# A change to a kernel

A Trainium2 kernel in Tile for eight cores. Each change is traced through the code before it is run; then its result is given, and at the end why.

## The inputs

From the reference program:

~~~python
D_MODEL = 1024
BATCH = 1
SEQ = 512
DEPTH = 1
HEAD_DIM = 64
N_ATT_HEADS = 6
N_KV_GROUPS = 2
ATT_WIDTH = N_ATT_HEADS * HEAD_DIM
KV_WIDTH = N_KV_GROUPS * HEAD_DIM
N_IDX_HEADS = 8
IDX_DIM = 32
TOPK_MAX = 256
Q_BLOCK = 128
CONV_CHANNELS = 384
SHORT_CONV_K = 3
N_CROSS_HEADS = 4
CROSS_WIDTH = N_CROSS_HEADS * HEAD_DIM
MEM_LEN = 256
N_BRANCHES = 3
D_FF = 2816
FFN_CONV_K = 3
ROPE_THETA = 500000.0
ROPE_FRACTION = 4
NORM_EPS = 1e-6
PROJ_SIZES = (ATT_WIDTH, KV_WIDTH, KV_WIDTH, N_IDX_HEADS * IDX_DIM, IDX_DIM, N_IDX_HEADS,
              3 * CONV_CHANNELS, CROSS_WIDTH, N_BRANCHES * D_MODEL)
PROJ_WIDTH = sum(PROJ_SIZES)
kernel_name = "hybrid_dsa_shortconv_memxattn_convffn"
_drawn_inputs = setup_float32
def setup_float32(seed: int = 0) -> dict:
    key = jax.random.key(0)
    ks = jax.random.split(key, 20)
    def w(k, shape, fan_in):
        return jax.random.normal(k, shape, jnp.float32) * fan_in ** -0.5
    def gain(k, shape):
        return 1.0 + 0.02 * jax.random.normal(k, shape, jnp.float32)
    return {
        "x": jax.random.normal(ks[0], (BATCH, SEQ, D_MODEL), jnp.float32),
        "mem": jax.random.normal(ks[1], (BATCH, MEM_LEN, D_MODEL), jnp.float32),
        "g_mix": gain(ks[2], (DEPTH, D_MODEL)),
        "w_in": w(ks[3], (DEPTH, D_MODEL, PROJ_WIDTH), D_MODEL),
        "b_gate": 0.02 * jax.random.normal(ks[4], (DEPTH, N_BRANCHES * D_MODEL), jnp.float32),
        "conv_w_short": w(ks[5], (DEPTH, SHORT_CONV_K, CONV_CHANNELS), SHORT_CONV_K),
        "w_att_out": w(ks[6], (DEPTH, ATT_WIDTH, D_MODEL), ATT_WIDTH),
        "w_conv_out": w(ks[7], (DEPTH, CONV_CHANNELS, D_MODEL), CONV_CHANNELS),
        "w_mem_out": w(ks[8], (DEPTH, CROSS_WIDTH, D_MODEL), CROSS_WIDTH),
        "w_o": w(ks[9], (DEPTH, D_MODEL, D_MODEL), D_MODEL),
        "g_mem": gain(ks[10], (DEPTH, D_MODEL)),
        "w_mem_kv": w(ks[11], (DEPTH, D_MODEL, 2 * CROSS_WIDTH), D_MODEL),
        "g_ffn": gain(ks[12], (DEPTH, D_MODEL)),
        "w_up": w(ks[13], (DEPTH, D_MODEL, 2 * D_FF), D_MODEL),
        "conv_w_ffn": w(ks[14], (DEPTH, FFN_CONV_K, 2 * D_FF), FFN_CONV_K),
        "w_down": w(ks[15], (DEPTH, D_FF, D_MODEL), D_FF),
        "g_final": gain(ks[16], (D_MODEL,)),
    }
def setup_float32(seed=0):
    import zlib
    import numpy as np
    out = dict(_drawn_inputs(seed))
    spreads = {}
    factors = {'b_gate': 8.0, 'g_mem': 8.0, 'g_ffn': 4.328, 'g_final': 2.864}
    for name, (base, spread) in spreads.items():
        noise = np.random.default_rng([zlib.crc32(name.encode()), seed]).standard_normal(out[name].shape)
        drawn = base * np.exp(spread * noise) if base else spread * noise
        out[name] = __import__('jax').numpy.asarray(drawn.astype(out[name].dtype))
    for name, factor in factors.items():
        out[name] = (out[name] * factor).astype(out[name].dtype)
    return out
def setup_inputs():
    return {k: jnp.asarray(v).astype(jnp.bfloat16) for k, v in setup_float32(0).items()}
~~~

## The kernel

This version passes the check below. Parts that the changes do not touch are left out, as marked.

~~~python
import ml_dtypes
import numpy as np
import concourse.bass as bass
from concourse import mybir
from concourse.mybir import ActivationFunctionType as F
from concourse.mybir import AluOpType as A
AX = mybir.AxisListType.X
BF = mybir.dt.bfloat16
F32 = mybir.dt.float32
EPS = 1e-6
BIG = 1e30
T8 = 8
ROUNDS = 5
TOPK = 128
THETA = 500000.0
def input_shard_spec():
    ax = ("core_a", "core_b", "hbm")
    return {
        "w_down": (None, ax, None),
        "mem": (None, ax, None),
    }
def _tables():
    p = np.arange(128)
    ident = np.eye(128, dtype=np.float32)
    j16 = (p[:, None] % 16 == p[None, :] % 16).astype(np.float32)
    cb = np.concatenate([ident, -ident * BIG, j16], axis=1)
    pair = (p[:, None] % 32 == p[None, :] % 32).astype(np.float32)
    mtq = np.zeros((128, 16), np.float32)
# ... lines 29 to 40 left out
    mask = np.zeros((8, 128, 128), np.float32)
    rope = np.zeros((8, 64, 48), np.float32)
    fa = (np.float32(THETA) ** (-np.arange(8, dtype=np.float32) / np.float32(8))).astype(np.float32)
    fi = (np.float32(THETA) ** (-np.arange(4, dtype=np.float32) / np.float32(4))).astype(np.float32)
    for c in range(8):
# ... lines 46 to 50 left out
        ai = (pos[:, None] * fi[None, :]).astype(np.float32).astype(np.float64)
        rope[c] = np.concatenate(
            [np.cos(aa), np.cos(aa), -np.sin(aa), np.sin(aa),
             np.cos(ai), np.cos(ai), -np.sin(ai), np.sin(ai)], 1)
    return cb.astype(ml_dtypes.bfloat16), cf, mask.astype(ml_dtypes.bfloat16), rope
def kernel(tc, ins, outs):
    nc = tc.nc
    G = [list(range(8))]
# ... lines 59 to 61 left out
    mask_d = nc.inline_tensor(maskv, name="mask_d")
    rope_d = nc.inline_tensor(ropev, name="rope_d")
    NCF = cfv.shape[1]
    pid = nc.sync.partition_id()
    V, S, P, PE = nc.vector, nc.scalar, nc.gpsimd, nc.tensor
    w_in = ins["w_in"][0]
    NOSYNC = mybir.DependencyInfo(mybir.DependencyClass.NoSync, mybir.DependencyReason.DATA)
    SYNC = mybir.DependencyInfo(mybir.DependencyClass.Sync, mybir.DependencyReason.DATA)
    with tc.sbuf_pool(name="sb", bufs=1) as sb, tc.psum_pool(name="ps", bufs=1) as ps:
        def T(name, shape, dt=BF, tag=None, bufs=1):
            if tag is None:
                return sb.tile(shape, dt, name=name)
            return sb.tile(shape, dt, name=name, tag=tag, bufs=bufs)
        def T5(name, shape):
            return T(name, shape, F32, tag="f512", bufs=5)
        def PS(name, tag, shape=(128, 512), dt=F32):
            bufs = {"S": 3, "a": 2, "g": 2, "t": 1}[tag]
            return ps.tile(list(shape), dt, name=name, tag=tag, bufs=bufs)
        kiT_src, kiT_all = T("kiT_src", [32, 64]), T("kiT_all", [32, 8, 64])
        hsrc, hT_all = T("hsrc", [128, 512]), T("hT_all", [128, 8, 512])
        qkT, kT_all = T("qkT", [128, 4, 4, 16]), T("kT_all", [128, 8, 64])
        kT_src = T("kT_src", [128, 64])
        vq_bf, v_all = T("vq_bf", [128, 384]), T("v_all", [128, 4, 128])
        kmT_src, kmT_all = T("kmT_src", [128, 64]), T("kmT_all", [128, 8, 64])
        vm_src, vm_all = T("vm_src", [32, 256]), T("vm_all", [128, 2, 256])
# ... lines 87 to 89 left out
        h2_all = [T(f"h2_all{i}", [128, 8, 256]) for i in range(2)]
        d_src = [None, None]
        d_all = [T(f"d_all{i}", [128, 8, 256]) for i in range(2)]
        o_src = [T(f"o_src{i}", [128, 256]) for i in range(2)]
        o_all = [T(f"o_all{i}", [128, 2, 4, 256]) for i in range(2)]
        big = []
        def ld(out, in_, lag=3):
            i = nc.sync.dma_start(out=out, in_=in_)
            if len(big) >= lag:
                tc.add_manual_dep(i.ins, big[-lag].ins.name, SYNC, reason="bounded loads in flight")
            big.append(i)
        cb = T("cb", [128, 384])
        S.dma_start(out=cb[:, 0:128], in_=cb_d[:, 0:128])
        w_idx = T("w_idx", [128, 8, 296], tag="wi")
        def ld_idx(eng, h):
            eng.dma_start(out=w_idx[:, 2 * h:2 * h + 2, :],
                          in_=w_in[256 * h:256 * h + 256, 640:936].rearrange("(k p) n -> p k n", p=128))
        ld_idx(S, 0)
        S.preload_act_table(F.Exp)
        vec = T("vec", [32, 128])
        vec2 = T("vec2", [32, 128])
        zt = T("zt", [128, 512])
        V.memset(zt[:], 0.0)
        V.memset(vec[:], 0.0)
        V.memset(vec2[:], 0.0)
        zrow = zt[0:1, :]
        x2 = T("x2", [128, 1024])
        xv = ins["x"][0].rearrange("(b c i) d -> c b i d", b=4, c=8, i=16)
        gmr = T("gmr", [8, 128])
        nc.sync.dma_start(out=gmr[:], in_=ins["g_mix"][0].rearrange("(k p) -> k p", p=128))
        nc.sync.dma_start(out=x2[0:64, :], in_=xv[bass.ds(pid, 1)])
        for h in range(1, 4):
            ld_idx(nc.sync, h)
        rope = T("rope", [64, 48], F32)
        nc.sync.dma_start(out=rope[:], in_=rope_d[bass.ds(pid, 1)])
        cf = T("cf", [128, NCF], F32)
        nc.sync.dma_start(out=cf[:], in_=cf_d[:, :])
        nc.sync.dma_start(out=cb[:, 128:384], in_=cb_d[:, 128:384])
        w_qkv = T("w_qkv", [128, 8, 640])
        for h in range(4):
            ld(w_qkv[:, 2 * h:2 * h + 2, :],
               w_in[256 * h:256 * h + 256, 0:640].rearrange("(k p) n -> p k n", p=128))
        mask = T("mask", [128, 128])
        nc.sync.dma_start(out=mask[:], in_=mask_d[bass.ds(pid, 1)])
        memr = T("memr", [32, 1024])
        nc.sync.dma_start(out=memr[:], in_=ins["mem"][0])
        nc.sync.dma_start(out=vec[8:16, :], in_=ins["g_mem"][0].rearrange("(k p) -> k p", p=128))
        nc.sync.dma_start(out=vec[16:19, :],
                          in_=ins["b_gate"][0].rearrange("(c j p) -> c j p", c=8, p=128)[bass.ds(pid, 1)])
        nc.sync.dma_start(out=vec[19:22, 0:48],
                          in_=ins["conv_w_short"][0].rearrange("t (c p) -> c t p", c=8)[bass.ds(pid, 1)])
        w_g = T("w_g", [128, 8, 384])
        gw = w_in[:, 2344:5416].rearrange("(k p) (c n) -> c p k n", p=128, c=8)
        for h in range(2):
            ld(w_g[:, 4 * h:4 * h + 4, :], gw[bass.ds(pid, 1), :, 4 * h:4 * h + 4, :])
        w_c = T("w_c", [128, 8, 3, 48])
        for k in (1, 2, 0):
            ld(w_c[:, :, k, :], w_in[:, 936 + 384 * k:936 + 384 * k + 384]
               .rearrange("(k p) (c n) -> c p k n", p=128, c=8)[bass.ds(pid, 1)])
        w_mkv = T("w_mkv", [128, 8, 512], tag="wm")
        def ld_mkv(half):
            for h in range(2):
                ld(w_mkv[:, 4 * h:4 * h + 4, 256 * half:256 * half + 256],
                   ins["w_mem_kv"][0][512 * h:512 * h + 512, 256 * half:256 * half + 256]
                   .rearrange("(k p) n -> p k n", p=128))
        ld_mkv(0)
        w_qc = T("w_qc", [128, 8, 256], tag="wqc")
        for h in range(2):
# ... lines 158 to 171 left out
        for h in range(8):
            ld(w_o[:, h, :], ins["w_o"][0][128 * h:128 * h + 128, :], lag=3)
        nc.sync.dma_start(out=vec2[0:8, :], in_=ins["g_ffn"][0].rearrange("(k p) -> k p", p=128))
        for gv in range(2):
            cw = ins["conv_w_ffn"][0][:, gv * 2816:(gv + 1) * 2816].rearrange("t (c n) -> c t n", c=8)
            r0 = 8 + gv * 9
            for j, m in enumerate((128, 128, 96)):
                nc.sync.dma_start(out=vec2[r0 + 3 * j:r0 + 3 * j + 3, 0:m], in_=cw[bass.ds(pid, 1), :, 128 * j:128 * j + m])
        w_up = T("w_up", [128, 8, 2, 352])
        for gv in range(2):
            uv = ins["w_up"][0][:, gv * 2816:(gv + 1) * 2816].rearrange("(k p) (c n) -> c p k n", p=128, c=8)
            for h in range(4):
                ld(w_up[:, 2 * h:2 * h + 2, gv, :], uv[bass.ds(pid, 1), :, 2 * h:2 * h + 2, :], lag=4)
        w_up_last = big[-1]
        w_d = T("w_d", [128, 3, 1024], tag="wm")
        late = []
        for j_, m_ in enumerate((128, 128, 96)):
            late.append(nc.sync.dma_start(out=w_d[0:m_, j_, :], in_=ins["w_down"][0][128 * j_:128 * j_ + m_, :]))
        gfin = T("gfin", [128, 256])
        for q in range(4):
            gl = nc.sync.dma_start(out=gfin[32 * q:32 * q + 32, :],
                              in_=ins["g_final"][256 * q:256 * q + 256].partition_broadcast(32))
            late.append(gl)
        ident, nident = cb[:, 0:128], cb[:, 128:256]
        j16b = cb[:, 256:384]
        j16f, pair, mtq, btg = cf[:, 0:128], cf[:, 128:256], cf[:, 256:272], cf[:, 272:276]
        NT = ROUNDS + 1
# ... lines 199 to 204 left out
        ) as cc:
            sems = list(cc.sems)
            def send(dst, src, **kw):
                s = sems.pop(0)
                n = cc.remote_dma_broadcast_einops(dst, src, remote_sem=s, **kw)
                return s, n, dst
            def recv(h):
                cc.wait_inc(h[0], h[1], acquire=[h[2]])
            order = tc.manual_schedule(engines={mybir.EngineType.PE})
            order.__enter__()
            def warm(n, tag="S"):
                dm = PS("dm", tag)
                for _ in range(n):
                    PE.matmul(dm[:], lhsT=zt[:, 0:128], rhs=zt[:], start=True, stop=True)
            warm(5)
            vps = PS("vps", "t", (128, 64), BF)
            PE.transpose(vps[:, 0:8], gmr[:], ident[0:8, 0:8])
            gmix = T("gmix", [128, 8], F32)
            V.tensor_copy(gmix[:], vps[:, 0:8])
            warm(2)
            nhalf = T("nhalf", [128, 1], F32)
            V.memset(nhalf[:], -0.5)
            def rstd_of(name, mean, p0, p1, eps=True, link=lambda e, i: None):
                r = T(name, [128, 1], F32)
                if eps:
                    ms = T(name + "_ms", [128, 1], F32)
                    link("V", V.tensor_scalar(out=ms[p0:p1], in0=mean, scalar1=EPS, scalar2=None, op0=A.add))
                    mean = ms[p0:p1]
                P.tensor_tensor(out=r[p0:p1], in0=mean, in1=nhalf[p0:p1], op=A.pow)
                return r
            def mean_eps(name, ss_):
                pp = PS(name, "t", (128, 4))
                PE.matmul(pp[:, 0:1], lhsT=pair, rhs=ss_, start=True, stop=True)
                return pp[:, 0:1]
            junk = T("junk", [128, 1024])
            ss = T("ss", [128, 1], F32)
            S.activation(out=junk[0:64], in_=x2[0:64, :], func=F.Square, scale=1.0 / 32, accum_out=ss[0:64])
            rstd = rstd_of("rstd", ss[0:64], 0, 64)
            xps = PS("xps", "a", (128, 8, 64), BF)
            for k in range(8):
                PE.transpose(xps[:, k, :], x2[0:64, k * 128:(k + 1) * 128], ident[0:64, 0:64])
            warm(1)
            xg = T("xg", [128, 8, 64])
            for h in range(2):
                V.tensor_tensor(out=xg[:, 4 * h:4 * h + 4], in0=xps[:, 4 * h:4 * h + 4],
                                in1=gmix[:, 4 * h:4 * h + 4].unsqueeze(2).to_broadcast([128, 4, 64]), op=A.mult)
            pi = PS("pi", "a")
            for k in range(8):
                PE.matmul(pi[0:64, 0:296], lhsT=xg[:, k, :], rhs=w_idx[:, k, :], start=k == 0, stop=k == 7)
            rt = T("rt", [64, 48], F32)
            V.tensor_scalar(out=rt[:], in0=rope[:], scalar1=rstd[0:64, :], scalar2=None, op0=A.mult)
            def do_rope(name, src, nh, half, c, s_, outs_, behind=lambda i: None):
                a = T(name + "_a", [64, nh, 2 * half], F32)
                b = T(name + "_b", [64, nh, 2 * half], F32)
                behind(V.tensor_tensor(out=a[:], in0=src[:, :, 0:2 * half],
                                in1=c.unsqueeze(1).to_broadcast([64, nh, 2 * half]), op=A.mult))
                behind(V.tensor_tensor(out=b[:, :, 0:half], in0=src[:, :, half:2 * half],
                                in1=s_[:, 0:half].unsqueeze(1).to_broadcast([64, nh, half]), op=A.mult))
                behind(V.tensor_tensor(out=b[:, :, half:2 * half], in0=src[:, :, 0:half],
                                in1=s_[:, half:2 * half].unsqueeze(1).to_broadcast([64, nh, half]), op=A.mult))
                for o, sl in outs_:
                    behind(V.tensor_tensor(out=o, in0=sl(a), in1=sl(b), op=A.add))
            qi_bf = T("qi_bf", [64, 9, 32])
            piv = pi[0:64, 0:288].rearrange("p (h d) -> p h d", d=32)
            S.activation(out=qi_bf[:, :, 8:32], in_=piv[:, :, 8:32], func=F.Copy, scale=rstd[0:64, :])
            do_rope("ri", piv, 9, 4, rt[:, 32:40], rt[:, 40:48], [(qi_bf[:, :, 0:8], lambda z: z[:])])
            wi = T("wi", [64, 8], F32)
            V.tensor_scalar(out=wi[:], in0=pi[0:64, 288:296], scalar1=rstd[0:64, :], scalar2=None, op0=A.mult)
            warm(3)
            ips = PS("ips", "a", (32, 9, 64), BF)
            for h in [8] + list(range(8)):
                PE.transpose(ips[:, h, :], qi_bf[:, h, :], ident[0:64, 0:64])
            V.tensor_copy(kiT_src[:], ips[:, 8, :])
            h_ki = send(kiT_all[:], kiT_src[:], repeat="R p f -> S p R f")
            qiT = T("qiT", [32, 4, 8, 16])
            V.tensor_copy(qiT[:].rearrange("p b h i -> p h b i"), ips[:, 0:8, :].rearrange("p h (b i) -> p h b i", b=4))
            wa = T("wa", [64, 8, 16], F32)
            V.tensor_tensor(out=wa[:], in0=mtq[0:64].unsqueeze(1).to_broadcast([64, 8, 16]),
                            in1=wi[:].unsqueeze(2).to_broadcast([64, 8, 16]), op=A.mult)
            wps = PS("wps", "t", (128, 4))
            PE.matmul(wps[:], lhsT=wa[:].rearrange("p a b -> p (a b)"), rhs=btg[0:64, :], start=True, stop=True)
            wcl = T("wcl", [128, 4], F32)
            V.tensor_copy(wcl[:], wps[:])
            wsel = T("wsel", [128, 3, 128])
            for g in (2, 1, 0):
                V.tensor_scalar(out=wsel[:, g, :], in0=j16b, scalar1=wcl[:, g + 1:g + 2], scalar2=None, op0=A.mult)
            jm = {1: j16b}
            for f in (9, 81):
                t_ = T(f"jm{f}", [128, 128])
                V.tensor_scalar(out=t_[:], in0=j16b, scalar1=float(f), scalar2=None, op0=A.mult)
                jm[f] = t_[:]
            def diag(name, r, n, behind=None):
                hi, lo = T(name + "h", [n, n]), T(name + "l", [n, n])
                i1 = V.tensor_scalar(out=hi[:], in0=ident[0:n, 0:n], scalar1=r[0:n, :], scalar2=None, op0=A.mult)
                i2 = V.scalar_tensor_tensor(out=lo[:], in0=ident[0:n, 0:n], scalar=r[0:n, :], in1=hi[:], op0=A.mult,
                                            op1=A.subtract)
                if behind:
                    behind(i1)
                    behind(i2)
                return hi, lo
            dx = diag("dx", rstd, 64)
            hps = PS("hps", "g", (128, 8, 64))
            for k in range(8):
                for e in range(2):
                    PE.matmul(hps[:, k, :], lhsT=x2[0:64, k * 128:(k + 1) * 128], rhs=dx[e][:], start=e == 0, stop=e == 1)
            V.tensor_tensor(out=hsrc[:].rearrange("p (k t) -> p k t", k=8), in0=hps[:],
                            in1=gmix[:].unsqueeze(2).to_broadcast([128, 8, 64]), op=A.mult)
            h_h = send(hT_all[:], hsrc[:], repeat="R p f -> S p R f")
            hv = hT_all[:].rearrange("p r (k t) -> p k r t", k=8)
            hn = hT_all[:].rearrange("p r (k b i) -> p k b r i", k=8, b=4)
            hd = {}
            kn = kT_all[:].rearrange("p r (b i) -> p b r i", b=4)
            pts, prs, dgs = [None] * 4, [None] * 4, [None] * 4
            rstdb = T("rstdb", [128, 1], F32)
            V.tensor_copy(rstdb[64:128, :], rstd[0:64, :])
            waiting = {}
            def defer(name, fn):
                waiting[name] = fn
            def pop(*names):
                for n_ in names or list(waiting):
                    if n_ in waiting:
                        waiting.pop(n_)()
            def qkv():
                pq = PS("pq", "g")
                pv = pq
                for k in range(8):
                    PE.matmul(pq[0:64, :], lhsT=xg[:, k, :], rhs=w_qkv[:, k, 0:512], start=k == 0, stop=k == 7,
                              skip_group_check=True)
                    PE.matmul(pv[64:128, 0:128], lhsT=xg[:, k, :], rhs=w_qkv[:, k, 512:640], start=k == 0, stop=k == 7,
                              skip_group_check=True)
                    if k < 7:
                        yield
                qkp = T("qkp", [64, 4, 2, 64])
                pqv = pq[0:64, :].rearrange("p (h d) -> p h d", d=64)
                def rope():
                    after(S.activation(out=qkp[:, 3, :, 16:64], in_=pqv[:, 6:8, 16:64], func=F.Copy, scale=rstd[0:64, :]), "S")
                    after(S.activation(out=qkp[:, 0:3, :, 16:64], in_=pqv[:, 0:6, 16:64].rearrange("p (g j) d -> p j g d", g=2),
                                 func=F.Copy, scale=rstd[0:64, :]), "S")
                    do_rope("ra", pqv, 8, 8, rt[:, 0:16], rt[:, 16:32],
                                          [(qkp[:, 3, :, 0:16], lambda z: z[:, 6:8, :]),
                                           (qkp[:, 0:3, :, 0:16], lambda z: z[:, 0:6, :].rearrange("p (g j) d -> p j g d", g=2))],
                                          after)
                    after(S.activation(out=vq_bf[64:128, 0:128], in_=pv[64:128, 0:128], func=F.Copy, scale=rstdb[64:128, :]), "S")
                defer("rope", rope)
                yield
                kps = PS("kps", "g", (128, 4, 64), BF)
                for j in (3, 0, 1, 2):
                    PE.transpose(kps[:, j, :], qkp[:, j].rearrange("p g d -> p (g d)"), ident[0:64, 0:64])
                V.tensor_copy(kT_src[:], kps[:, 3, :])
                V.tensor_copy(qkT[:].rearrange("p b j i -> p j b i"), kps[:].rearrange("p j (b i) -> p j b i", b=4))
                hd["v"] = send(v_all[:], vq_bf[64:128, 0:128], repeat="R (b i) f -> S (R i) b f", sizes=dict(b=4, i=16))
                hd["k"] = send(kT_all[:], kT_src[:], repeat="R p f -> S p R f")
                yield
            def last_gate():
                tg = T5("tg2", [128, 512])
                pgs = [PS(f"pg2{e}", "g", (128, 256)) for e in range(2)]
                for e in range(2):
                    sl = slice(256 * e, 256 * e + 256)
                    for k in range(8):
                        PE.matmul(pgs[e][:], lhsT=w_g[:, k, 256:384], rhs=hv[:, k, 4 * e:4 * e + 4], start=k == 0, stop=k == 7,
                                  skip_group_check=True)
                    chain("S", S.activation(out=tg[:, sl], in_=pgs[e][:], func=F.Tanh, scale=0.5, bias=hbg[:, 2:3]))
                    P.tensor_scalar(out=g_src[:, 4 * e:4 * e + 4, 128:192], in0=tg[:, sl].rearrange("p (s t) -> p s t", s=4),
                                    scalar1=0.5, scalar2=0.5, op0=A.mult, op1=A.add)
                hd["g"] = send(g_all[:], g_src[:], rearrange="R p S f -> S p R f")
                yield
            def gates(js):
                for j in js:
                    pg = PS(f"pg{j}", "g")
                    for k in range(8):
                        PE.matmul(pg[:], lhsT=w_g[:, k, 128 * j:128 * j + 128], rhs=hv[:, k], start=k == 0, stop=k == 7)
                        if k < 7:
                            yield
                    tg = T5(f"tg{j}", [128, 512])
                    a_ = S.activation(out=tg[:], in_=pg[:], func=F.Tanh, scale=0.5, bias=hbg[:, j:j + 1])
                    if j:
                        chain("S", a_)
                    P.tensor_scalar(out=g_src[:, :, 64 * j:64 * j + 64], in0=tg[:].rearrange("p (s t) -> p s t", s=8),
                                    scalar1=0.5, scalar2=0.5, op0=A.mult, op1=A.add)
                    yield
            def logits(g):
                w = 128 * (g + 1)
                lg = PS(f"lg{g}", "gaSa"[g])
                for hg in range(2):
                    sl = slice(64 * hg, 64 * hg + 64)
                    PE.matmul(lg[sl, 0:w], lhsT=qkT[sl, g].rearrange("p j i -> p (j i)"), rhs=kn[sl, 0:g + 1],
                              start=True, stop=False, skip_group_check=True)
                if g == 0:
                    PE.matmul(lg[:, 0:128], lhsT=ident, rhs=mask[:], start=False, stop=True, skip_group_check=True)
                lgs[g] = lg
            lgs, mxs = [None] * 4, [None] * 4
            def unselect(g):
                w = 128 * (g + 1)
                nm = T(f"nm{g}", [128, w], tag="rn", bufs=3)
                if g == 3:
                    i_ = V.tensor_scalar(out=nm[:], in0=sc[g][:, 0:w], scalar1=th[:, g - 1, ROUNDS:NT], scalar2=None, op0=A.is_lt)
                else:
                    i_ = V.tensor_scalar(out=nm[:], in0=sc[g][:, 0:w], scalar1=th[:, g - 1, ROUNDS:NT], scalar2=0.0,
                                         op0=A.add, op1=A.is_lt)
                chain("V", i_)
                PE.matmul(lgs[g][:, 0:w], lhsT=nident, rhs=nm[:], start=False, stop=True, skip_group_check=True)
            def rowmax(g, link=True):
                w = 128 * (g + 1)
# ... lines 408 to 414 left out
                sm = T(f"sm{g}", [128, 1], F32)
                e_ = S.activation(out=pr[:], in_=lgs[g][:, 0:w], func=F.Exp, scale=0.125, bias=mx[:], accum_out=sm[:])
                if link:
                    chain("S", e_)
                prs[g], mxs[g] = pr, sm
            def rowdiag(g, link=True):
                i1 = V.reciprocal(out=mxs[g][:], in_=mxs[g][:])
                dg = T(f"dg{g}", [128, 128])
                i2 = V.tensor_scalar(out=dg[:], in0=ident, scalar1=mxs[g][:], scalar2=None, op0=A.mult)
                if link:
                    chain("V", i1)
                    chain("V", i2)
                dgs[g] = dg
            def attend_b(g):
                pt = PS(f"pt{g}", "t" if g == 3 else "S", (128, 4, 128))
                for b in range(g + 1):
                    PE.matmul(pt[:, b, :], lhsT=prs[g][:, 128 * b:128 * b + 128], rhs=dgs[g][:], start=True, stop=True)
                prT = T(f"prT{g}", [128, g + 1, 128])
                if g in (0, 2):
                    chain("V", V.tensor_copy(prT[:], pt[:, 0:g + 1, :]))
                else:
                    chain("S", S.copy(prT[:], pt[:, 0:g + 1, :]))
                pts[g] = prT
            def first_block():
                recv(hd["v"])
                recv(hd["k"])
                logits(0)
                yield
                defer("mx0", lambda: rowmax(0))
                yield
                yield
                logits(3)
                logits(1)
                hd["lg3"] = True
                yield
            def memory_kv():
                ssm = T("ssm", [32, 1], F32)
                sqm = S.activation(out=junk[0:32, :], in_=memr[:], func=F.Square, scale=1.0 / 32, accum_out=ssm[:])
                tc.add_manual_dep(sqm.ins, hd["rlast"].ins.name, NOSYNC, reason="behind the scores")
                rstm = rstd_of("rstm", ssm[:], 0, 32)
                yield
                dm_ = diag("dmem", rstm, 32, lambda i: chain("V", i))
                yield
                mps = PS("mps", "g", (128, 8, 32))
# ... lines 459 to 461 left out
                mT = T("mT", [128, 8, 32])
                V.tensor_tensor(out=mT[:], in0=mps[:], in1=gmem.unsqueeze(2).to_broadcast([128, 8, 32]), op=A.mult)
                yield
                pk = PS("pk", "g", (128, 2, 32))
# ... lines 466 to 481 left out
            def memory_q():
# ... lines 483 to 491 left out
                yield
                defer("qcT", lambda: chain("V", V.tensor_tensor(out=qcT[:, 1], in0=pqc[:], in1=qcT[:, 0], op=A.subtract)))
                yield
            def short_conv():
# ... lines 496 to 504 left out
                V.memset(z[:, 0:2], 0.0)
                defer("z", lambda: chain("V", V.tensor_tensor(out=z[:, 2:514], in0=pc[0:48, :], in1=u_sb[:], op=A.mult)))
                yield
                pcb = PS("pcb", "a", (128, 256))
# ... lines 509 to 530 left out
            def memory_attention():
# ... lines 532 to 542 left out
                chain("V", V.tensor_reduce(out=mm[:], in_=pml[:], axis=AX, op=A.max))
                chain("V", V.tensor_scalar(out=mm[:], in0=mm[:], scalar1=-0.125, scalar2=None, op0=A.mult))
                pmx = T("pmx", [128, 2, 256])
                msum = T("msum", [128, 2], F32)
                for hp in range(2):
                    chain("S", S.activation(out=pmx[:, hp, :], in_=pml[:, hp, :], func=F.Exp, scale=0.125,
                                            bias=mm[:, hp:hp + 1], accum_out=msum[:, hp:hp + 1]))
                    yield
                after(V.reciprocal(out=msum[:], in_=msum[:]))
                mdg = T("mdg", [128, 2, 128])
                for hp in range(2):
                    V.tensor_scalar(out=mdg[:, hp, :], in0=ident, scalar1=msum[:, hp:hp + 1], scalar2=None, op0=A.mult)
                yield
                pmt = PS("pmt", "g", (128, 4, 128))
# ... lines 557 to 572 left out
                chain("V", V.tensor_copy(moT[:], pmo[:]))
# ... lines 574 to 579 left out
            def mem_out():
                pym = PS("pym", "g", (128, 8, 64))
                for d in range(8):
                    for k in range(2):
                        PE.matmul(pym[:, d, :], lhsT=w_mo[:, k, 128 * d:128 * d + 128], rhs=hd["moT"][:, k, :],
                                  start=k == 0, stop=k == 1)
                pyx["m"] = pym
            def conv_out():
                recv(hd["c"])
                pyc = PS("pyc", "g", (128, 8, 64))
                for d in range(8):
                    for r in range(3):
                        PE.matmul(pyc[:, d, :], lhsT=w_co[:, r, 128 * d:128 * d + 128], rhs=c_all[:, r, :],
                                  start=r == 0, stop=r == 2)
                pyx["c"] = pyc
            kv, cv = memory_kv(), short_conv()
            def more(gen, n):
                for _ in range(n):
                    next(gen, None)
            def chained():
                def some(gen, n):
                    for _ in range(n):
                        if next(gen, "end") == "end":
                            return
                        yield
# ... lines 605 to 633 left out
            def fill(n):
                for _ in range(n):
                    next(work, None)
            last = {}
            def chain(eng, i):
                if eng in last:
                    tc.add_manual_dep(i.ins, last[eng].ins.name, NOSYNC, reason="search order")
                last[eng] = i
            def after(i, eng="V"):
                if eng in last:
                    tc.add_manual_dep(i.ins, last[eng].ins.name, NOSYNC, reason="behind the search's ops so far")
# ... lines 645 to 648 left out
            TB = T("TB", [128, 3, NT + 1], F32)
            with tc.high_priority():
# ... lines 651 to 653 left out
                for g in (3, 2, 1):
# ... lines 655 to 661 left out
                    else:
                        rlast = S.activation(out=rel[g][:], in_=xx[g][:, 0:w], func=F.Relu)
                    t0 = w if g < 3 else 0
                    if g < 3:
                        thp[g] = sc[g][:, t0:t0 + NT]
                        PE.matmul(thp[g], lhsT=zrow[:, 0:128], rhs=zrow[:, 0:NT], start=True, stop=False, skip_group_check=True)
                hd["rlast"] = rlast
            fill(2)
            with tc.high_priority():
                for g in (3, 2, 1):
                    w = 128 * (g + 1)
                    PE.matmul(sc[g][:, 0:w], lhsT=wsel[:, g - 1, :], rhs=rel[g][:], start=g == 3, stop=True,
                              skip_group_check=True)
                    if g == 3:
                        thp[g] = PS("thp", "t")[:, 0:NT]
                        PE.matmul(thp[g], lhsT=zrow[:, 0:128], rhs=zrow[:, 0:NT], start=True, stop=False, skip_group_check=True)
                    R_[g] = T(f"R{g}", [128, 1], F32)
                def bracket(g):
                    w = 128 * (g + 1)
                    chain("V", V.tensor_reduce(out=R_[g][:], in_=sc[g][:, 0:w], axis=AX, op=A.max, apply_absolute_value=True))
                    chain("V", V.tensor_scalar(out=TB[:, g - 1, :], in0=tbc[:, g - 1, :], scalar1=R_[g][:], scalar2=None,
                                               op0=A.mult))
            def masked(g):
                w = 128 * (g + 1)
                with tc.high_priority():
                    PE.matmul(sc[g][:, w - 128:w], lhsT=ident, rhs=mask[:], start=False, stop=True, skip_group_check=True)
            th = T("th", [128, 3, NT], F32)
            cnt = T("cnt", [128, 3, ROUNDS], F32)
# ... lines 690 to 692 left out
            VOTE = [(81, 81), (9, 81), (1, 81), (1, 9), (1, 1)]
            def count(g, k):
                with tc.high_priority():
                    w = 128 * (g + 1)
                    cur = TB[:, g - 1, 0:1] if k == 0 else th[:, g - 1, k:k + 1]
                    c = cnt[:, g - 1, k:k + 1]
                    if g == 3:
                        chain("V", V.tensor_scalar(out=jv[:, 0:w], in0=sc[g][:, 0:w], scalar1=cur, scalar2=0.0, op0=A.is_ge,
                                                   op1=A.add, accum_out=c))
                    else:
                        chain("S", S.activation(out=ja[:, 0:w], in_=sc[g][:, 0:w], func=F.Sign, bias=cur, accum_out=c))
            with tc.high_priority():
                bracket(3)
# ... lines 706 to 712 left out
            count(1, 0)
            v1ps = PS("v1ps", "a", (128, 32), BF)
            PE.transpose(v1ps[:], vec[:, :], ident[0:32, 0:32])
            vt = T("vt", [128, 32], F32)
            V.tensor_copy(vt[:], v1ps[:])
# ... lines 718 to 721 left out
            for t in range(3):
                P.tensor_scalar(out=dw[:, t, :], in0=ident[0:48, 0:48], scalar1=wsc[0:48, t:t + 1], scalar2=None, op0=A.mult)
            with tc.high_priority():
                bracket(2)
            fill(2)
            masked(2)
            def vote(g, k):
                with tc.high_priority():
                    c0 = TOPK - 0.5 if g == 3 else 2 * TOPK - 0.5 - 128 * (g + 1)
                    chain("V", V.tensor_scalar(out=bw[:, g - 1, k:k + 1], in0=cnt[:, g - 1, k:k + 1], scalar1=c0,
                                               scalar2=float(VOTE[k][1]), op0=A.is_ge, op1=A.mult))
                    PE.matmul(thp[g][:, k + 1:NT], lhsT=jm[VOTE[k][0]],
                                         rhs=bw[:, g - 1, k:k + 1].to_broadcast([128, NT - 1 - k]),
                                         start=False, stop=k == ROUNDS - 1, skip_group_check=True)
            def step(g, k):
                with tc.high_priority():
                    chain("V", V.scalar_tensor_tensor(out=th[:, g - 1, k + 1:k + 2], in0=thp[g][:, k + 1:k + 2],
                                                      scalar=TB[:, g - 1, NT:NT + 1], in1=TB[:, g - 1, k + 1:k + 2],
                                                      op0=A.mult, op1=A.add))
            if True:
                NF = 3
                for k in range(ROUNDS):
# ... lines 744 to 754 left out
                    vote(2, k)
                    pop({0: "rope"}.get(k, "-"))
                    if k < ROUNDS - 1:
                        fill(NF)
# ... lines 759 to 794 left out
            def weighted(c):
                pao = PS(f"pao{c}", "S", (128, 3, 32))
                for g in (2 * c + 1, 2 * c):
                    for hg in range(2):
                        sl = slice(64 * hg, 64 * hg + 64)
                        for b in range(g + 1):
                            PE.matmul(pao[sl, :, 16 * (g % 2):16 * (g % 2) + 16], lhsT=v_all[:, b, sl],
                                      rhs=pts[g][:, b, 64 * hg:64 * hg + 48], start=b == 0, stop=b == g,
                                      skip_group_check=True)
                chain("V", V.tensor_copy(oT[:, :, 32 * c:32 * c + 32], pao[:]))
            px = [PS(f"px{c}", "S") for c in range(2)]
            mg_a = T("mg_a", [128, 8, 64])
            mg = T("mg", [128, 8, 64])
            def rows(c, lhsT, rhs, first=False):
                for q in range(4):
                    PE.matmul(px[c][32 * q:32 * q + 32, 0:256], lhsT=lhsT, rhs=rhs[:, 256 * q:256 * q + 256],
                              start=first, stop=False, skip_group_check=True)
            def base(c):
                rows(c, ident[0:64, 32 * c:32 * c + 32], x2[0:64, :], True)
            def selected():
                pyx["a"] = []
                for e in range(2):
                    pya = PS(f"pya{e}", "a", (128, 4, 64))
                    for d in range(4):
                        for j in range(3):
                            PE.matmul(pya[:, d, :], lhsT=w_ao[:, j, 512 * e + 128 * d:512 * e + 128 * d + 128],
                                      rhs=oT[:, j, :], start=j == 0, stop=j == 2)
                    pyx["a"].append(pya)
            def add_selected(c):
                ts_ = slice(32 * c, 32 * c + 32)
                for e in range(2):
                    d4 = slice(4 * e, 4 * e + 4)
                    chain("V", V.tensor_tensor(out=mg_a[:, d4, ts_], in0=pyx["a"][e][:, :, ts_], in1=gt[:, d4, ts_], op=A.mult))
                    if c == 0:
                        chain("V", V.tensor_tensor(out=mg[:, d4, ts_], in0=mg_m[:, d4, ts_], in1=mg_a[:, d4, ts_], op=A.add))
                if c:
                    plus(mg, mg_m, mg_a, c)
            def total(c, ks):
                for k in ks:
                    rows(c, mg[:, k, 32 * c:32 * c + 32], w_o[:, k, :])
# ... lines 835 to 838 left out
            def norm_a(c):
                sq2[c] = S.activation(out=junk[:, 0:256], in_=px[c][:, 0:256], func=F.Square, scale=1.0 / 32, accum_out=ss2[:, c:c + 1])
            def norm_b(c):
                rst = rstd_of(f"rst2{c}", mean_eps(f"pp{c}", ss2[:, c:c + 1]), 0, 128, link=chain)
                chain("V", V.tensor_copy(xb[:, c, :], px[c][:, 0:256]))
                V.tensor_scalar(out=dg2[:, c, :], in0=ident, scalar1=rst[:], scalar2=None, op0=A.mult)
            def norm_c(c):
                hp_ = PS(f"hp{c}", "g", (128, 2, 4, 32))
                for e in range(2):
                    PE.matmul(hp_[:, e].rearrange("p q t -> p (q t)"), lhsT=xb[:, c, 128 * e:128 * e + 128], rhs=dg2[:, c, :],
                              start=True, stop=True)
                hop[c] = V.tensor_tensor(out=h2src[c][:].rearrange("p (e q t) -> p e q t", e=2, q=4), in0=hp_[:],
                                in1=gfv.unsqueeze(3).to_broadcast([128, 2, 4, 32]), op=A.mult)
                h_h2[c] = send(h2_all[c][:], h2src[c][:], repeat="R p f -> S p R f")
            with tc.high_priority():
# ... lines 854 to 858 left out
            with tc.high_priority():
                def gated(o, src, j0, c):
                    ts_ = slice(32 * c, 32 * c + 32)
                    chain("V", V.tensor_tensor(out=o[:, :, ts_], in0=src[:, :, ts_], in1=gt[:, j0:j0 + 8, ts_], op=A.mult))
                def plus(o, a, b, c):
                    ts_ = slice(32 * c, 32 * c + 32)
                    chain("V", V.tensor_tensor(out=o[:, :, ts_], in0=a[:, :, ts_], in1=b[:, :, ts_], op=A.add))
# ... lines 866 to 874 left out
            with tc.high_priority():
                total(0, range(8))
            v2ps = PS("v2ps", "g", (128, 32), BF)
            PE.transpose(v2ps[:], vec2[:, :], ident[0:32, 0:32])
            vt2 = T("vt2", [128, 32], F32)
            S.copy(vt2[:], v2ps[:])
# ... lines 881 to 883 left out
            def wf(gv, t, j):
                r = 8 + gv * 9 + 3 * j + t
                return vt2[:, r:r + 1]
# ... lines 887 to 897 left out
            tc.add_manual_dep(pre.ins, sq2[1].ins.name, NOSYNC, reason="behind the last use of the exp set")
# ... lines 899 to 902 left out
            tc.add_manual_dep(w_up_last.ins, hop[0].ins.name, SYNC, reason="behind the exchange of the FFN's input")
            for l_ in late:
                tc.add_manual_dep(l_.ins, hop[1].ins.name, SYNC, reason="behind the exchange of the FFN's input")
            tails = T("tails", [128, 6, 2], F32)
            act = [[], []]
            def up(c):
                recv(h_h2[c])
                v_ = h2_all[c][:].rearrange("p r (e q b i) -> p e q b r i", e=2, q=4, b=2)
                for j, m in enumerate((128, 128, 96)):
# ... lines 912 to 914 left out
                    for gv in range(2):
# ... lines 916 to 921 left out
                        for k in range(8):
                            PE.matmul(p_[0:m, 2:258], lhsT=w_up[:, k, gv, 128 * j:128 * j + m], rhs=v_[:, k % 2, k // 2],
                                      start=k == 0, stop=k == 7, skip_group_check=True)
                        if c == 0:
                          with tc.high_priority():
                            V.tensor_copy(tails[0:m, 2 * j + gv, :], p_[0:m, 256:258])
                        pu.append(p_)
                    c0 = T(f"c0{c}{j}", [128, 256], F32, tag="c0", bufs=3)
                    S.activation(out=c0[0:m, :], in_=pu[0][0:m, 2:258], func=F.Copy, scale=wf(0, 2, j)[0:m])
                    for t in (1, 0):
                        V.scalar_tensor_tensor(out=c0[0:m, :], in0=pu[0][0:m, t:t + 256], scalar=wf(0, t, j)[0:m],
                                               in1=c0[0:m, :], op0=A.mult, op1=A.add)
                    sg = T(f"sg{c}{j}", [128, 256], tag="sg", bufs=3)
                    S.activation(out=sg[0:m, :], in_=c0[0:m, :], func=F.Silu)
                    tp = T(f"tp{c}{j}", [128, 3, 256], tag="tp", bufs=3)
                    for t in (2, 1, 0):
                        S.activation(out=tp[0:m, t, :], in_=pu[1][0:m, t:t + 256], func=F.Copy, scale=wf(1, t, j)[0:m])
                    V.tensor_tensor(out=tp[0:m, 2, :], in0=tp[0:m, 2, :], in1=tp[0:m, 1, :], op=A.add)
                    V.tensor_tensor(out=tp[0:m, 2, :], in0=tp[0:m, 2, :], in1=tp[0:m, 0, :], op=A.add)
# ... lines 941 to 946 left out
            def down(c):
                d_src[c] = T(f"d_src{c}", [128, 8, 256], tag=("wi", "wqc")[c])
                pd = [None] * 4
                def part(i, j):
# ... lines 951 to 953 left out
                    for e in range(2):
                        for q in range(4):
                            PE.matmul(pd[i][32 * q:32 * q + 32, e, :], lhsT=av[0:m, 2 * i + e, :],
                                      rhs=w_d[0:m, j, 256 * q:256 * q + 256], start=j == 0 and e == 0, stop=j == 2,
                                      skip_group_check=True)
                    if j == 2:
                        if i % 2 == 0:
# ... lines 961 to 963 left out
                def last():
                    for e in range(2):
                        p_ = PS(f"pdl{e}", "ta"[e], (128, 256))
                        for j in range(3):
                            av, m = act[c][j]
                            for q in range(4):
                                PE.matmul(p_[32 * q:32 * q + 32, :], lhsT=av[0:m, 6 + e, :],
                                          rhs=w_d[0:m, j, 256 * q:256 * q + 256], start=j == 0, stop=j == 2,
                                          skip_group_check=True)
                        (V.tensor_copy if e else S.copy)(d_src[c][:, 6 + e, :], p_[:])
# ... lines 974 to 984 left out
            def gather(c):
                recv(h_d[c])
                for r in range(8):
                    PE.matmul(px[c][:, 0:256], lhsT=ident, rhs=d_all[c][:, r, :], start=False, stop=r == 7,
                              skip_group_check=True)
# ... lines 990 to 1018 left out
            for c in range(2):
                for b in range(2):
# ... lines 1021 to 1023 left out
                    if b and not c:
                        tc.add_manual_dep(st.ins, o_stt[0].ins.name, SYNC, reason="behind the exchange of the second half")
~~~

## The check

Each version is built for the chip and then run in the instruction-level simulator with its race detector on. The run must end, and the outputs must be finite and agree with the reference within bounds. A version can fail by a data race, a semaphore race, a deadlock, NaN or inf, wrong values, a read of memory that it has not written, or a refusal by the build. The simulator fills memory that was never written with NaN and refuses most reads of bytes that still belong to an earlier tile. Tile gives a tile its slot at its first write; tiles of one tag take their slots in the order in which the code first writes them, while other ready work may be reordered; a deadlock over slots is found when the kernel is built.

## Change 1, to the kernel above

~~~diff
--- before.py
+++ after.py
@@ -120,8 +120,9 @@
         nc.sync.dma_start(out=x2[0:64, :], in_=xv[bass.ds(pid, 1)])
         for h in range(1, 4):
             ld_idx(nc.sync, h)
-        rope = T("rope", [64, 48], F32)
-        nc.sync.dma_start(out=rope[:], in_=rope_d[bass.ds(pid, 1)])
+        rope = T("rope", [128, 48], F32)
+        for e in range(2):
+            nc.sync.dma_start(out=rope[64 * e:64 * e + 64, :], in_=rope_d[bass.ds(pid, 1)])
         cf = T("cf", [128, NCF], F32)
         nc.sync.dma_start(out=cf[:], in_=cf_d[:, :])
         nc.sync.dma_start(out=cb[:, 128:384], in_=cb_d[:, 128:384])
@@ -251,23 +252,23 @@
             pi = PS("pi", "a")
             for k in range(8):
                 PE.matmul(pi[0:64, 0:296], lhsT=xg[:, k, :], rhs=w_idx[:, k, :], start=k == 0, stop=k == 7)
-            rt = T("rt", [64, 48], F32)
-            V.tensor_scalar(out=rt[:], in0=rope[:], scalar1=rstd[0:64, :], scalar2=None, op0=A.mult)
-            def do_rope(name, src, nh, half, c, s_, outs_, behind=lambda i: None):
-                a = T(name + "_a", [64, nh, 2 * half], F32)
-                b = T(name + "_b", [64, nh, 2 * half], F32)
+            rt = T("rt", [128, 48], F32)
+            V.tensor_scalar(out=rt[0:64], in0=rope[0:64], scalar1=rstd[0:64, :], scalar2=None, op0=A.mult)
+            def do_rope(n, name, src, nh, half, c, s_, outs_, behind=lambda i: None):
+                a = T(name + "_a", [n, nh, 2 * half], F32)
+                b = T(name + "_b", [n, nh, 2 * half], F32)
                 behind(V.tensor_tensor(out=a[:], in0=src[:, :, 0:2 * half],
-                                in1=c.unsqueeze(1).to_broadcast([64, nh, 2 * half]), op=A.mult))
+                                in1=c.unsqueeze(1).to_broadcast([n, nh, 2 * half]), op=A.mult))
                 behind(V.tensor_tensor(out=b[:, :, 0:half], in0=src[:, :, half:2 * half],
-                                in1=s_[:, 0:half].unsqueeze(1).to_broadcast([64, nh, half]), op=A.mult))
+                                in1=s_[:, 0:half].unsqueeze(1).to_broadcast([n, nh, half]), op=A.mult))
                 behind(V.tensor_tensor(out=b[:, :, half:2 * half], in0=src[:, :, 0:half],
-                                in1=s_[:, half:2 * half].unsqueeze(1).to_broadcast([64, nh, half]), op=A.mult))
+                                in1=s_[:, half:2 * half].unsqueeze(1).to_broadcast([n, nh, half]), op=A.mult))
                 for o, sl in outs_:
                     behind(V.tensor_tensor(out=o, in0=sl(a), in1=sl(b), op=A.add))
             qi_bf = T("qi_bf", [64, 9, 32])
             piv = pi[0:64, 0:288].rearrange("p (h d) -> p h d", d=32)
             S.activation(out=qi_bf[:, :, 8:32], in_=piv[:, :, 8:32], func=F.Copy, scale=rstd[0:64, :])
-            do_rope("ri", piv, 9, 4, rt[:, 32:40], rt[:, 40:48], [(qi_bf[:, :, 0:8], lambda z: z[:])])
+            do_rope(64, "ri", piv, 9, 4, rt[0:64, 32:40], rt[0:64, 40:48], [(qi_bf[:, :, 0:8], lambda z: z[:])])
             wi = T("wi", [64, 8], F32)
             V.tensor_scalar(out=wi[:], in0=pi[0:64, 288:296], scalar1=rstd[0:64, :], scalar2=None, op0=A.mult)
             warm(3)
@@ -316,7 +317,9 @@
             kn = kT_all[:].rearrange("p r (b i) -> p b r i", b=4)
             pts, prs, dgs = [None] * 4, [None] * 4, [None] * 4
             rstdb = T("rstdb", [128, 1], F32)
-            V.tensor_copy(rstdb[64:128, :], rstd[0:64, :])
+            for e in range(2):
+                V.tensor_copy(rstdb[64 * e:64 * e + 64, :], rstd[0:64, :])
+            V.tensor_scalar(out=rt[64:128, 0:32], in0=rope[64:128, 0:32], scalar1=rstdb[64:128, :], scalar2=None, op0=A.mult)
             waiting = {}
             def defer(name, fn):
                 waiting[name] = fn
@@ -326,32 +329,34 @@
                         waiting.pop(n_)()
             def qkv():
                 pq = PS("pq", "g")
-                pv = pq
                 for k in range(8):
-                    PE.matmul(pq[0:64, :], lhsT=xg[:, k, :], rhs=w_qkv[:, k, 0:512], start=k == 0, stop=k == 7,
+                    wq = w_qkv[:, k, 0:384].rearrange("p (g j d) -> p j g d", g=2, j=3)
+                    PE.matmul(pq[0:64, 0:256], lhsT=xg[:, k, :], rhs=wq[:, 0:2], start=k == 0, stop=k == 7,
                               skip_group_check=True)
-                    PE.matmul(pv[64:128, 0:128], lhsT=xg[:, k, :], rhs=w_qkv[:, k, 512:640], start=k == 0, stop=k == 7,
+                    PE.matmul(pq[64:128, 0:128], lhsT=xg[:, k, :], rhs=wq[:, 2], start=k == 0, stop=k == 7,
+                              skip_group_check=True)
+                    PE.matmul(pq[64:128, 128:384], lhsT=xg[:, k, :], rhs=w_qkv[:, k, 384:640], start=k == 0, stop=k == 7,
                               skip_group_check=True)
                     if k < 7:
                         yield
-                qkp = T("qkp", [64, 4, 2, 64])
-                pqv = pq[0:64, :].rearrange("p (h d) -> p h d", d=64)
+                qkp = T("qkp", [128, 2, 2, 64])
+                pqv = pq[:, 0:256].rearrange("p (h d) -> p h d", d=64)
                 def rope():
-                    after(S.activation(out=qkp[:, 3, :, 16:64], in_=pqv[:, 6:8, 16:64], func=F.Copy, scale=rstd[0:64, :]), "S")
-                    after(S.activation(out=qkp[:, 0:3, :, 16:64], in_=pqv[:, 0:6, 16:64].rearrange("p (g j) d -> p j g d", g=2),
-                                 func=F.Copy, scale=rstd[0:64, :]), "S")
-                    do_rope("ra", pqv, 8, 8, rt[:, 0:16], rt[:, 16:32],
-                                          [(qkp[:, 3, :, 0:16], lambda z: z[:, 6:8, :]),
-                                           (qkp[:, 0:3, :, 0:16], lambda z: z[:, 0:6, :].rearrange("p (g j) d -> p j g d", g=2))],
-                                          after)
-                    after(S.activation(out=vq_bf[64:128, 0:128], in_=pv[64:128, 0:128], func=F.Copy, scale=rstdb[64:128, :]), "S")
+                    after(S.activation(out=qkp[:, :, :, 16:64], in_=pqv[:, :, 16:64].rearrange("p (j g) d -> p j g d", g=2),
+                                       func=F.Copy, scale=rstdb[:]), "S")
+                    do_rope(128, "ra", pqv, 4, 8, rt[:, 0:16], rt[:, 16:32],
+                            [(qkp[:, :, :, 0:16], lambda z: z[:].rearrange("p (j g) d -> p j g d", g=2))], after)
+                    after(S.activation(out=vq_bf[64:128, 0:128], in_=pq[64:128, 256:384], func=F.Copy,
+                                       scale=rstdb[64:128, :]), "S")
                 defer("rope", rope)
                 yield
-                kps = PS("kps", "g", (128, 4, 64), BF)
-                for j in (3, 0, 1, 2):
-                    PE.transpose(kps[:, j, :], qkp[:, j].rearrange("p g d -> p (g d)"), ident[0:64, 0:64])
-                V.tensor_copy(kT_src[:], kps[:, 3, :])
-                V.tensor_copy(qkT[:].rearrange("p b j i -> p j b i"), kps[:].rearrange("p j (b i) -> p j b i", b=4))
+                kps = PS("kps", "g", (128, 2, 2, 64), BF)
+                for j in (1, 0):
+                    PE.transpose(kps[:, j].rearrange("p e t -> p (e t)"), qkp[:, j].rearrange("p g d -> p (g d)"), ident)
+                V.tensor_copy(kT_src[:], kps[:, 1, 1, :])
+                for e in range(2):
+                    V.tensor_copy(qkT[:, :, 2 * e:2 * e + 2 - e].rearrange("p b j i -> p j b i"),
+                                  kps[:, 0:2 - e, e].rearrange("p j (b i) -> p j b i", b=4))
                 hd["v"] = send(v_all[:], vq_bf[64:128, 0:128], repeat="R (b i) f -> S (R i) b f", sizes=dict(b=4, i=16))
                 hd["k"] = send(kT_all[:], kT_src[:], repeat="R p f -> S p R f")
                 yield
~~~

### Trace

1. The diff, hunk by hunk.
 - `rope` grows to 128 partitions and is loaded twice from `rope_d`.
 - `rt` grows to 128 partitions. `rt[0:64]` is written as before, and `do_rope` takes a row count `n`.
 - `rstdb` is written on both halves, and `rt[64:128, 0:32]` is written from `rope[64:128]` and `rstdb[64:128]`.
 - `qkv` uses three matmul streams into one tile `pq` (tag "g"): `pq[0:64, 0:256]`, `pq[64:128, 0:128]`, `pq[64:128, 128:384]`.
 - `qkp` becomes [128, 2, 2, 64], and the rope and scaling run on 128 rows.
 - `kps` becomes [128, 2, 2, 64] bf16 with two full transposes. `kT_src` is copied from `kps[:, 1, 1]`, and `qkT` is written by two copies.

2. Rope tables. The loop writes partitions 0:64 and 64:128 of `rope`, so all 48 columns are filled on every row. `rt[0:64]` gets all 48 columns and `rt[64:128]` gets columns 0:32. The "ri" call reads `rt[0:64, 32:48]`; the "ra" call reads `rt[:, 0:16]` and `rt[:, 16:32]`. Every byte read has a writer. For the upper half, both SBUF operands, `rope[64:128]` and the pointer scalar `rstdb[64:128]`, start at partition 64.

3. `rstdb`. The two copies fill rows 0:64 and 64:128 from `rstd[0:64]`. The uses `scale=rstdb[:]` and `scale=rstdb[64:128, :]` come afterwards in code order, and Tile orders them by their data. Nothing is open here.

4. Weight view. `w_qkv[:, k, 0:384]` is split "(g j d)" into `p j g d`, so head g*3+j is addressed as [j, g], with strides 64 and 192 elements. `wq[:, 0:2]` gives 2*2*64 = 256 columns, matching `pq[0:64, 0:256]`. `wq[:, 2]` gives 128 columns. `w_qkv[:, k, 384:640]` gives 256 columns: k lands in 128:256 and v in 256:384. Below partition 64 the view `pqv` holds j=0 and j=1; above it, q j=2 and k. The v read at `pq[64:128, 256:384]` agrees with that.

5. Accumulation in `pq`. Is one group's start harmless to the others? The tile is 512 fp32 wide, one 2 KiB bank. The first stream is in quadrants 0 and 1, alone. The second and third both lie in quadrants 2 and 3 of that bank, and both have `start=k == 0`.
 - k=0: the second stream clears bits, writes columns 0:128 and sets their bits. The third then starts. The Trainium skill's PSUM page states that a start clears the written bits of the whole 2 KiB bank over the quadrants written, so the bits of columns 0:128 go clear; columns 128:384 are then set.
 - k=1: the second stream has no start and finds clear bits, so it overwrites. The k=0 product is lost and the bits are set again. The third stream adds.
 - k=4 and k=7: both add normally.
 The result for q j=2 (heads 2 and 5) is the sum over k=1..7 instead of k=0..7. `skip_group_check=True` means no group check is requested here. This is a finite wrong value: one eighth of the contraction is missing for two of six heads.

6. Rope on 128 rows. `a` and `b` are [128, 4, 16]; the source slice is [128, 4, 16] and the broadcasts use n=128. Each V instruction takes at most one PSUM input: `src` is PSUM and the other operand is SBUF. The output `qkp[:, :, :, 0:16]` is [128, 2, 2, 16], and the view of `z` with g=2 has the same shape. The Copy activation fills 16:64. `qkp` is complete.

7. Transposes. `kps` has 256 bf16 elements per partition, 512 bytes, within one bank. For j=1 and j=0, `qkp[:, j]` is 128 by 128 and `ident` is 128 by 128. The output is indexed [g d, e, t]. The contents are: [0, 0] = q j=0, [1, 0] = q j=1, [0, 1] = q j=2, [1, 1] = k. `kT_src` takes [1, 1], which is right.

8. Copies into `qkT`, shape [128, b=4, j=4, i=16].
 - e=0: `qkT[:, :, 0:2]` from `kps[:, 0:2, 0]`, so j=0 and j=1.
 - e=1: the slice is 2*1 : 2+2-1 = 2:3, from `kps[:, 0:1, 1]`, so j=2.
 No trip writes j=3. The old code copied all four j, with k in j=3.

9. Does anyone read j=3? `logits(g)` uses `lhsT=qkT[sl, g].rearrange("p j i -> p (j i)")`, which spans all four j: 64 stationary columns, of which 48..63 are j=3. This runs for g=0, then 3 and 1, in `first_block`, with `sl` = 0:64 and 64:128. The tile was created by `T("qkT", [128, 4, 4, 16])`, with its own name and one buffer, and the printed lines hold no other write to it. So columns 48..63 of every `lhsT` come from bytes never written, which the simulator holds as NaN.

10. Would the junk rows stay apart? `weighted` drops them with `64 * hg:64 * hg + 48`, which might suggest they do not matter. But `attend_b` computes `prs[g]` against the diagonal `dgs[g]`, contracting over all 128 rows. A NaN in rows 48..63 or 112..127 of `pr`, times a zero of the diagonal, is still NaN and reaches every column of `pt`. So even a simulator that let the first read through would carry NaN into the kept rows. The body of `rowmax` is partly left out, but the matmul read precedes it.

11. Remaining places. The sends of `vq_bf[64:128, 0:128]` and `kT_src` keep their shapes and semaphores, and no wait is removed. The extra DMA of `rope` is an ordinary load on the sync queue. Growth in SBUF is a few hundred bytes per partition.

12. Weighing. Two faults follow from printed lines on every schedule: the lost k=0 product in `pq` (finite, seen only at the comparison) and the read of unwritten `qkT[:, :, 3]` in `logits(0)`, met during the run. The latter is met first as a failure; its symptom could also be reported as NaN downstream, but its origin is the read of never-written bytes. The forecast is a failure by that read.

Verdict before the run: it reads memory that it has not written, or goes out of bounds (chance of passing: 3 in 100).

### Result

The version read memory that it had not written, or went out of bounds.

~~~text
concourse.bass_interp.WorkerFailure: Worker process crashed during simulation: 1 (exit code 1), 2 (exit code 1), 3 (exit code 1), 7 (exit code 1), 8 (exit code 1)
Worker 1 raised RuntimeError: Attempt to read data for sbuf tensor qkT_106 (id: 10) accessed memory that's partially uninitialized
(The other workers' errors are in this exception's `raised`, and on stderr.)
~~~

## Trying a fix

Step 9 of the trace finds it: "partially uninitialized" on `qkT_106` is `qkT[:, :, 3]`, read by `logits`; step 8 has the short slice. Its copy must also take `kps[:, 1, 1]`. Step 5's lost k=0 product in `pq` is mended too.

~~~diff
--- before.py
+++ after.py
@@ -336,5 +336,5 @@
                     PE.matmul(pq[64:128, 0:128], lhsT=xg[:, k, :], rhs=wq[:, 2], start=k == 0, stop=k == 7,
                               skip_group_check=True)
-                    PE.matmul(pq[64:128, 128:384], lhsT=xg[:, k, :], rhs=w_qkv[:, k, 384:640], start=k == 0, stop=k == 7,
+                    PE.matmul(pq[64:128, 128:384], lhsT=xg[:, k, :], rhs=w_qkv[:, k, 384:640], start=False, stop=k == 7,
                               skip_group_check=True)
                     if k < 7:
@@ -356,6 +356,6 @@
                 V.tensor_copy(kT_src[:], kps[:, 1, 1, :])
                 for e in range(2):
-                    V.tensor_copy(qkT[:, :, 2 * e:2 * e + 2 - e].rearrange("p b j i -> p j b i"),
-                                  kps[:, 0:2 - e, e].rearrange("p j (b i) -> p j b i", b=4))
+                    V.tensor_copy(qkT[:, :, 2 * e:2 * e + 2].rearrange("p b j i -> p j b i"),
+                                  kps[:, :, e].rearrange("p j (b i) -> p j b i", b=4))
                 hd["v"] = send(v_all[:], vq_bf[64:128, 0:128], repeat="R (b i) f -> S (R i) b f", sizes=dict(b=4, i=16))
                 hd["k"] = send(kT_all[:], kT_src[:], repeat="R p f -> S p R f")
~~~

Both trips now copy two j, so `qkT` is written whole, with k in j=3 as in the first kernel. In `pq`, the second stream's start at k=0 clears the bits of quadrants 2 and 3; the third, now without a start, overwrites columns 128:384 once, then adds. The printed PE order is manual, so that start stays ahead. No space or wait is added. A value fault in left-out lines remains the small risk. Chance of passing: 90 in 100.

The patched version passed the check.

The pass confirms that the full copies into `qkT` close the reported read; the patched version was not run on a chip. This part cures the fault and gives up no overlap and no part of the change. The `start=False` on the third `pq` stream follows the PSUM rule in step 5.

## Why change 1 failed

The deciding rule rests on the statement of the check and the printed message: a matmul's read of never-written bytes stops the run, even where the results that they feed are later dropped. Before the change one copy of all of `kps[:]` filled `qkT`, with k in the fourth slot, so the rows that `weighted` drops were still defined.

On a chip (not run) finite stale bytes would be multiplied by the zeros of `dgs[g]` and dropped, while stale NaN or inf could spread through `attend_b`.

The trace in hindsight. Steps 8 and 9 decided it and hold.

Step 11 is false: "Growth in SBUF is a few hundred bytes" should be a fall of 1024 bytes per partition. `qkp` goes from 1024 to 512 bytes, and `ra_a` and `ra_b` from 512 to 256 each.

Step 5's loss follows from the Trainium skill's PSUM page. The first run stopped before any comparison, and the patched version no longer has the second start.

Step 10's NaN spread was not reached; it passes through the partly left-out `rowmax`.

To carry over. When a change splits one full copy of a tile into several sliced copies, evaluate each slice with its trip number and compare the union of written indices with everything that later instructions read of the tile, including padding slots whose results are later dropped.
